# A change to a kernel

A Trainium2 kernel in raw Bass. Each change is traced through the code before it is run; then its result is given, and at the end why.

## The inputs

From the reference program:

~~~python
D_MODEL = 1024
BATCH = 1
SEQ = 256
DEPTH = 1
DEC_BATCH = 1
DEC_SEQ = 1024
PAST_LEN = 512
GRID_W = 64
HEAD_DIM = 64
ATTN_SCALE = HEAD_DIM ** -0.5
EPS = 1e-6
NA_HEADS = 8
NA_WIDTH = NA_HEADS * HEAD_DIM
NA_KH = 8
NA_KW = 16
NA_QCB = 16
NA_KCB = 32
NA_NCB = GRID_W // NA_QCB
WA_Q_HEADS = 8
WA_KV_HEADS = 2
WA_GROUP = WA_Q_HEADS // WA_KV_HEADS
WA_WIDTH = WA_Q_HEADS * HEAD_DIM
WA_KV_WIDTH = WA_KV_HEADS * HEAD_DIM
WINDOW = 128
WA_BLOCK = 128
ROPE_HALF = HEAD_DIM // 2
ROPE_BASE = 10000.0
IN_SPLITS = (NA_WIDTH, NA_WIDTH, NA_WIDTH, NA_WIDTH,
             WA_WIDTH, WA_KV_WIDTH, WA_KV_WIDTH, WA_WIDTH,
             D_MODEL, D_MODEL)
D_IN = 4 * NA_WIDTH + 2 * WA_WIDTH + 2 * WA_KV_WIDTH + 2 * D_MODEL
kernel_name = "hybrid_natten_swa_diffusion_step"
_drawn_inputs = setup_inputs
def setup_inputs(seed: int = 0) -> dict:
    key = jax.random.key(seed)
    ks = jax.random.split(key, 20)
    f32 = jnp.float32
    nrm = lambda k, shp, s: jax.random.normal(k, shp, f32) * s
    return {
        "x_prompt": nrm(ks[0], (BATCH, SEQ, D_MODEL), 1.0),
        "x_sample": nrm(ks[1], (DEC_BATCH, DEC_SEQ, D_MODEL), 1.0),
        "cache_a_k": nrm(ks[2], (DEC_BATCH, DEPTH, PAST_LEN, NA_HEADS, HEAD_DIM), 1.0),
        "cache_a_v": nrm(ks[3], (DEC_BATCH, DEPTH, PAST_LEN, NA_HEADS, HEAD_DIM), 1.0),
        "cache_b_k": nrm(ks[4], (DEC_BATCH, DEPTH, PAST_LEN, WA_KV_HEADS, HEAD_DIM), 1.0),
        "cache_b_v": nrm(ks[5], (DEC_BATCH, DEPTH, PAST_LEN, WA_KV_HEADS, HEAD_DIM), 1.0),
        "c": nrm(ks[6], (DEC_BATCH, D_MODEL), 1.0),
        "c_ctx": nrm(ks[7], (D_MODEL,), 1.0),
        "w_ada": nrm(ks[8], (DEPTH, D_MODEL, 3 * D_MODEL), D_MODEL ** -0.5),
        "b_ada": nrm(ks[9], (DEPTH, 3 * D_MODEL), 0.02),
        "w_in": nrm(ks[10], (DEPTH, D_MODEL, D_IN), D_MODEL ** -0.5),
        "rpb_a": nrm(ks[11], (DEPTH, NA_HEADS, 2 * NA_KH - 1, 2 * NA_KW - 1), 0.1),
        "sink_b": nrm(ks[12], (DEPTH, WA_Q_HEADS), 0.5),
        "w_br_a": nrm(ks[13], (DEPTH, NA_WIDTH, D_MODEL), NA_WIDTH ** -0.5),
        "w_br_b": nrm(ks[14], (DEPTH, WA_WIDTH, D_MODEL), WA_WIDTH ** -0.5),
        "w_out": nrm(ks[15], (DEPTH, D_MODEL, D_MODEL), D_MODEL ** -0.5),
        "final_norm_g": 1.0 + nrm(ks[16], (D_MODEL,), 0.02),
    }
def setup_inputs(seed=0):
    import zlib
    import numpy as np
    out = dict(_drawn_inputs(seed))
    spreads = {}
    factors = {'cache_a_k': 3.364,
     'cache_a_v': 3.015,
     'cache_b_k': 3.808,
     'cache_b_v': 3.406,
     'rpb_a': 64.0,
     'sink_b': 28.856,
     'final_norm_g': 8.197}
    for name, (base, spread) in spreads.items():
        noise = np.random.default_rng([zlib.crc32(name.encode()), seed]).standard_normal(out[name].shape)
        drawn = base * np.exp(spread * noise) if base else spread * noise
        out[name] = __import__('jax').numpy.asarray(drawn.astype(out[name].dtype))
    for name, factor in factors.items():
        out[name] = (out[name] * factor).astype(out[name].dtype)
    return out
~~~

## The kernel

This version passes the check below. Parts that the changes do not touch are left out, as marked.

~~~python
from contextlib import ExitStack
import numpy as np
import concourse.bass as bass
from concourse import mybir
F32 = mybir.dt.float32
F32R = mybir.dt.float32r
ALU = mybir.AluOpType
ACT = mybir.ActivationFunctionType
AX = mybir.AxisListType
P = 128
D = 1024
KD = D // P
LAT, PROMPT = 1024, 256
TOK = LAT + PROMPT
PAST = 512
HD = 64
# ... lines 17 to 28 left out
NB = KR * KC
# ... lines 30 to 34 left out
VH = 10
UNIT = 320
UNITS = TOK // UNIT
GROUPS = [(0, 512), (512, 512), (1024, 256)]
GATE_BLOCKS = 24
GPP = 3
STEPS = 10
# ... lines 42 to 44 left out
def split_mm(eng, out, lhs, rhs, n_k, begun=None):
    for k in range(n_k):
        for i, (a, b) in enumerate(((0, 0), (0, 1), (1, 0))):
            mm = eng.matmul(out, lhs(a, k), rhs(b, k), start=(k == 0 and i == 0), stop=(k == n_k - 1 and i == 2))
            if begun is not None and k == 0 and i == 0:
                mm.then_inc(begun, 1)
    return mm
def split(eng, hi, lo, src, one, hi_sem, hi_value, lo_sem):
    eng.tensor_tensor(hi, src, one[:, :].to_broadcast(list(src.shape)), ALU.mult).then_inc(hi_sem, 1)
    eng.wait_ge(hi_sem, hi_value)
    eng.tensor_tensor(lo, src, hi.bitcast(F32), ALU.subtract).then_inc(lo_sem, 1)
def startup(nc, io, hm, ident, wv, wkb):
    with ExitStack() as ctx:
        def sb(name, shape, dt=F32):
            return ctx.enter_context(nc.sbuf_tensor(name, shape, dt))
        def ps(name, shape):
            return ctx.enter_context(nc.psum_tensor(name, shape, F32))
        def sem(name):
            return nc.alloc_semaphore(name=name)
        XG = [(0, 4), (4, 4), (8, 2)]
        x4, x2 = sb("x4", [P, 2, 4, D]), sb("x2", [P, 2, D])
        wada = sb("wada", [P, 4, D])
        vraw = sb("vraw", [P, 2, VH * HD])
        h32 = sb("h32", [P, 2, 512])
        modrow = wada[0:2, 0:2, :].rearrange("p a b -> p (a b)")
        kraw = wada[:, 3, :]
        ccol = sb("ccol", [P, KD, 2])
        scol = sb("scol", [P, KD, 2])
# ... lines 73 to 79 left out
        one = sb("one", [P, 1])
        mod_ps = ps("mod_ps", [P, 4, 512])
        t_ps = ps("t_ps", [P, 2, 512])
# ... lines 83 to 89 stand in the diff
        sq_done, rms_done, rstd_done, xn_done, xt_done = (
            sem(n) for n in ("sq_done", "rms_done", "rstd_done", "xn_done", "xt_done"))
        h_done, hi_done, lo_done, v_hi, v_lo, k_hi, k_lo = (
# ... lines 93 to 98 stand in the diff
        def _(sp):
            def load_x(g):
                t0, n = XG[g]
# ... lines 102 to 138 stand in the diff
            act.activation(scol[:, :, :], ccol[:, :, :], ACT.Silu).then_inc(silu_done, 1)
            act.wait_ge(eps_set, 1)
            def norms(g):
                t0, n = XG[g]
                act.wait_ge(x_in[g], 16)
                for t in range(n):
                    if t0 + t > 0:
                        act.wait_ge(sq_done, t0 + t)
                    act.activation(junk[:, :], x(g)[:, t, :], ACT.Square, accum_out=ss[:, t0 + t:t0 + t + 1]
                                   ).then_inc(sq_done, 1)
                act.wait_ge(sq_done, t0 + n)
# ... lines 150 to 159 stand in the diff
                if i >= 2:
                    act.wait_ge(lo_done, i - 1)
# ... lines 162 to 164 left out
        @block.tensor
        def _(pe):
# ... lines 167 to 175 stand in the diff
            pe.wait_ge(mod_row, 1)
            for b in range(2 * KD):
                mm = pe.transpose(mod_ps[:, 0, 2 * b:2 * b + 2], modrow[:, b * P:(b + 1) * P], ident[0:2, 0:2])
            mm.then_inc(mod_t, 1)
            for i, (g, k) in enumerate(chunks):
# ... lines 181 to 183 left out
                for t in range(XG[g][1]):
                    mm = pe.transpose(t_ps[:, i % 2, t * P:(t + 1) * P], x(g)[:, t, k * P:(k + 1) * P], ident[:, :])
                mm.then_inc(xt_done, 1)
        @block.vector
        def _(dve):
            def normalise(g):
                t0, n = XG[g]
                dve.wait_ge(rms_done, g + 1)
                dve.reciprocal(rstd[:, t0:t0 + n], rms[:, t0:t0 + n]).then_inc(rstd_done, 1)
                dve.wait_ge(rstd_done, g + 1)
                for t in range(n):
# ... lines 195 to 201 stand in the diff
            dve.wait_ge(small_in, 32)
            for s in range(2):
                dve.tensor_tensor(modc[:, :, s], mod_ps[:, 0, 0:4 * KD].rearrange("p (b s) -> p b s", s=2)[:, :, s],
                                  bcol[:, :], ALU.add).then_inc(mod_c, 1)
            dve.wait_ge(mod_c, 2)
# ... lines 207 to 213 stand in the diff
                dve.tensor_copy(hm[:, 0, k, t0:t0 + n], h32[:, i % 2, 0:n]).then_inc(hi_done, 1)
                dve.wait_ge(hi_done, i + 1)
                dve.tensor_tensor(hm[:, 1, k, t0:t0 + n], h32[:, i % 2, 0:n], hm[:, 0, k, t0:t0 + n].bitcast(F32),
                                  ALU.subtract).then_inc(lo_done, 1)
SWAP16 = [(i + 16) % 32 for i in range(32)]
def values(nc, io, hm, wv, wkb, wq, craw):
    with ExitStack() as ctx:
        def sb(name, shape, dt=F32):
            return ctx.enter_context(nc.sbuf_tensor(name, shape, dt))
        def ps(name, shape):
            return ctx.enter_context(nc.psum_tensor(name, shape, F32))
        def sem(name):
            return nc.alloc_semaphore(name=name)
        vst = sb("vst", [P, 2, VH, 2 * HD], F32R)
        vout = sb("vout", [P, 2, VH * HD])
        kst = sb("kst", [P, 2, TOK], F32R)
        kout = sb("kout", [P, PROMPT])
        cos, sin = sb("cos_v", [P, LAT]), sb("sin_v", [P, LAT])
        raw, swp, rot = sb("raw_v", [P, 512]), sb("swp_v", [P, 512]), sb("rot_v", [P, 512])
# ... lines 233 to 246 stand in the diff
            sem(n) for n in ("k_raw", "k_swp", "k_cos", "k_sin", "k_rot", "kv_hi", "kv_lo", "k_copy", "k_out"))
        block = ctx.enter_context(nc.Block())
        TT = TOK // P
        NU = 2 * TT
        HW = VH * HD // 2
        @block.sync
        def _(sp):
            sp.dma_start(gcc[:, :, :], io["c_col"]).then_inc(small_in, 16)
# ... lines 255 to 260 stand in the diff
            load_gate_weights(1)
            sp.dma_start(craw[:, :], io["w_q"][0]).then_inc(q_in, 16)
            for t in range(TT):
# ... lines 264 to 269 stand in the diff
                if t * P >= LAT:
                    s = t - LAT // P
                    sp.wait_ge(v_copy, 2 * s + 2)
                    sp.dma_start(io["new_av"][s * P:(s + 1) * P, :], vout[:, s, 0:8 * HD]).then_inc(vo_out, 16)
# ... lines 274 to 285 stand in the diff
            sp.wait_ge(g_out, 16)
# ... lines 287 to 297 stand in the diff
                    if k == 0:
                        pe.wait_ge(silu_done, 1)
                    pe.wait_ge(wg_in[k % 2], 16 * (k // 2 + 1))
                    for c in range(2):
# ... lines 302 to 352 stand in the diff
                if g < 2:
                    dve.tensor_tensor(rot[:, :], raw[:, :], cos[:, t0:t0 + n], ALU.mult).then_inc(k_cos, 1)
                    dve.stream_shuffle(swp[:, :], raw[:, :], SWAP16).then_inc(k_swp, 1)
                    dve.wait_ge(k_sin, g + 1)
                    dve.wait_ge(k_cos, g + 1)
                    dve.tensor_tensor(rot[:, :], rot[:, :], swp[:, :], ALU.add).then_inc(k_rot, 1)
                    dve.wait_ge(k_rot, g + 1)
                else:
                    dve.tensor_copy(kout[:, :], rot[:, 0:n]).then_inc(k_copy, 1)
                dve.tensor_copy(kst[:, 0, t0:t0 + n], rot[:, 0:n]).then_inc(k_hi, 1)
# ... lines 363 to 368 stand in the diff
                              ).then_inc(g_row, 1)
def pairs(nc, io, hm, ident, wq, craw, branch):
    A = branch == "a"
    with ExitStack() as ctx:
        def sb(name, shape, dt=F32):
            return ctx.enter_context(nc.sbuf_tensor(f"{name}_{branch}", shape, dt))
        def ps(name, shape):
            return ctx.enter_context(nc.psum_tensor(f"{name}_{branch}", shape, F32))
        def sem(name):
            return nc.alloc_semaphore(name=f"{name}_{branch}")
        wkg = sb("wkg", [P, 2, 2, D], F32R)
        wraw = sb("wraw", [P, D])
# ... lines 381 to 393 left out
        one = sb("one", [P, 1])
# ... lines 395 to 399 left out
        if A:
# ... lines 401 to 404 left out
            kout = sb("kout", [P, PROMPT])
        else:
            band = sb("band", [P, 3, NB])
            cos, sin = sb("cos", [P, LAT]), sb("sin", [P, LAT])
            raw, swp, rot = sb("raw", [P, 512]), sb("swp", [P, 512]), sb("rot", [P, 512])
# ... lines 410 to 418 left out
        PROJ = 2 if A else 1
# ... lines 420 to 434 left out
        w_in, q_in = sem("w_in"), sem("q_in")
        craw_in, w_hi, w_lo = sem("craw_in"), sem("w_hi"), sem("w_lo")
# ... lines 437 to 481 left out
        def _(sp):
            with sp.Fori(0, PAIRS) as p:
# ... lines 484 to 506 left out
                else:
                    kv = p // 2
# ... lines 509 to 576 left out
        def _(pe):
            with pe.Fori(0, PAIRS) as p:
                pe.wait_ge(exp_done, p * 2 * STEPS)
                for n in range(NG):
                    i, g, bank = PROJECTED[n]
                    t0, tn = GROUPS[g]
# ... lines 583 to 587 left out
                    mm = split_mm(pe, s_ps[:, bank, 0:tn], lambda a, k: wt(i, a, k),
                                  lambda b, k: hm[:, b, k, t0:t0 + tn], KD, w_begun if n % 3 == 0 else None)
                    mm.then_inc(proj_done, 1)
                def unit(u):
                    i, t0 = PROJ + u // UNITS, (u % UNITS) * UNIT
                    if u % UNITS == 0:
                        pe.wait_ge(w_lo, p * TILES + i)
                    pe.wait_ge(g_done, p * GPP * UNITS + u)
                    mm = split_mm(pe, d_ps[:, 0:UNIT], lambda a, k: wt(i, a, k),
                                  lambda b, k: hm[:, b, k, t0:t0 + UNIT], KD, w_begun if u % UNITS == 0 else None)
                    mm.then_inc(d_done, 1)
# ... lines 599 to 608 left out
                def scores(s):
# ... lines 610 to 618 left out
                    for t in range(2):
                        if s < 2:
                            mm = score(s, t, s_ps[:, 2 * t, 0:PROMPT], lambda h, r: kk[r, h, LAT:TOK])
                            continue
                        score(s, t, s_ps[:, 2 * t + s % 2, :], lambda h, r: kc[r, h, :])
                        if A:
                            j = (s - 2) % 4
                            mm = score(s, t, near_bank(s, t),
                                       lambda h, r: grid(kk[r, h, :], 4 * t, KR, KC0[j], KC))
                        else:
                            w0 = min(max(s - 3, 0), 5) * P
                            mm = score(s, t, near_bank(s, t), lambda h, r: kk[r, h, w0:w0 + NB])
                    mm.then_inc(s_done, 1)
                def transposes(s, c):
# ... lines 633 to 637 left out
                    for b, (kb, t) in enumerate(chunk_blocks(s)[c]):
                        mm = pe.transpose(t_ps[:, n % 2, b * P:(b + 1) * P], probs_block(s, t, kb), ident[:, :])
                    mm.then_inc(t_done, 1)
                def weighted(s, half):
                    if s == 0:
                        pe.wait_ge(vw_in, (p + 1) * 16 * (17 if A else 2))
                    last_chunk = CHUNKS[s] if half or s < 2 else 2
                    pe.wait_ge(lo_done, p * NCHUNK + CHUNK0[s] + last_chunk)
                    if half == 0:
# ... lines 647 to 650 left out
                    elif half == 0:
# ... lines 652 to 660 left out
                    for n, (v, b0, c0, nb) in enumerate(work):
                        for part in range(2):
                            mm = pe.matmul(o_ps[:, c0 * P:(c0 + nb) * P], v, pt[:, part, b0 * P:(b0 + nb) * P],
                                           start=(half == 0 and n == 0 and part == 0),
                                           stop=((half == 1 or s < 2) and n == len(work) - 1 and part == 1),
                                           skip_group_check=True)
                    mm.then_inc(pvb_done if half else pva_done, 1)
                for s in range(STEPS + 1):
                    if s < STEPS:
# ... lines 670 to 684 stand in the diff
            if A:
                act.dma_start(rowm[:, :, :], io["rowmask"]).then_inc(const_in, 16)
# ... lines 687 to 692 left out
            with act.Fori(0, PAIRS) as p:
                act.wait_ge(craw_in, (p + 1) * 32)
                for h in range(2):
                    r0 = HD * h
                    act.activation(kc[r0:r0 + HD, h, :], craw[r0:r0 + HD, 0:PAST], ACT.Copy,
                                   scale=QSCALE if A else 1.0).then_inc(ckh, 1)
                act.activation(vc[:, :, :, 0:HD],
                               craw[:, PAST:PAST + 4 * CH * HD].rearrange("p (b h c) -> p b h c", h=CH, c=HD),
                               ACT.Copy).then_inc(cvh, 1)
                for n in range(NG):
                    _, g, bank = PROJECTED[n]
                    t0, tn = GROUPS[g]
                    tok, bank = slice(t0, t0 + tn), s_ps[:, bank, 0:tn]
                    act.wait_ge(proj_done, p * NG + n + 1)
                    if A and n < 3:
                        act.activation(tiled(q1[0:HD, 0, tok]), rows(bank[0:HD, :]), ACT.Copy).then_inc(xa, 1)
                        act.wait_ge(xd, p * 9 + 2 * n + 1)
                        act.activation(tiled(q1[0:HD, 1, tok]), rows(bank[HD:P, :]), ACT.Copy).then_inc(xa, 1)
                    elif A:
                        act.activation(kk[0:HD, 0, tok], bank[0:HD, :], ACT.Copy, scale=QSCALE).then_inc(xa, 1)
                    else:
# ... lines 714 to 717 left out
                        act.activation((rot if g == 2 else raw)[:, 0:tn], bank, ACT.Copy, scale=QSCALE).then_inc(r_raw, 1)
# ... lines 719 to 725 left out
                if A:
                    act.wait_ge(ko_done, p + 1)
                    act.dma_start(io["new_ak"][p], kout[:, :]).then_inc(ko_out, 16)
                def high(s, chunks):
                    for c in chunks:
                        n = CHUNK0[s] + c
                        cols = len(chunk_blocks(s)[c]) * P
                        act.wait_ge(t_done, p * NCHUNK + n + 1)
                        if c == 0:
                            act.wait_ge(pva_done, p * STEPS + s)
                        if c == 2:
                            act.wait_ge(pvb_done, p * (STEPS - 2) + s - 2)
                        act.activation(pt[:, 0, c * 512:c * 512 + cols], t_ps[:, n % 2, 0:cols], ACT.Copy
                                       ).then_inc(hi_done, 1)
# ... lines 740 to 757 left out
                def gate(u):
                    act.wait_ge(d_done, p * GPP * UNITS + u + 1)
                    act.wait_ge(g_out[u % 2], (p * (GPP * UNITS // 2) + u // 2) * 16)
                    act.activation(gst[:, u % 2, :], d_ps[:, 0:UNIT], ACT.Copy).then_inc(g_done, 1)
                    if u > 0:
                        gate_out(u - 1)
                def low_half(s):
# ... lines 765 to 768 left out
                    act.wait_ge(o_done, p * STEPS + s)
                    act.activation(otmp[:, :], o_ps[HD:P, 0:2 * P], ACT.Copy).then_inc(ot_done, 1)
# ... lines 771 to 784 stand in the diff
                act.dma_start(io["o_d"][p + base], ost[:, :]).then_inc(o_out, 16)
            act.wait_ge(g_out[0], PAIRS * GPP * UNITS // 2 * 16)
# ... lines 787 to 791 left out
        def _(dve):
# ... lines 793 to 796 left out
            with dve.Fori(0, PAIRS) as p:
                if not A:
                    dve.tensor_copy(nsk[:, :], nsink[:, bass.ds(p * 2, 2)]).then_inc(nsk_done, 1)
                for h in range(2):
                    r0, r1 = HD * h, HD * (1 - h)
                    dve.wait_ge(ckh, p * 2 + h + 1)
                    dve.scalar_tensor_tensor(out=kc[r1:r1 + HD, h, :], in0=craw[r0:r0 + HD, 0:PAST],
                                             scalar=QSCALE if A else 1.0, in1=kc[r0:r0 + HD, h, :].bitcast(F32),
                                             op0=ALU.mult, op1=ALU.subtract).then_inc(c_split, 1)
                dve.wait_ge(cvh, p + 1)
                dve.tensor_tensor(vc[:, :, :, HD:],
                                  craw[:, PAST:PAST + 4 * CH * HD].rearrange("p (b h c) -> p b h c", h=CH, c=HD),
                                  vc[:, :, :, 0:HD].bitcast(F32), ALU.subtract).then_inc(c_split, 1)
                for n in range(NG):
                    _, g, bank = PROJECTED[n]
                    t0, tn = GROUPS[g]
                    tok, bank = slice(t0, t0 + tn), s_ps[:, bank, 0:tn]
                    if A:
                        dve.wait_ge(proj_done, p * NG + n + 1)
                    if A and n < 3:
# ... lines 817 to 819 left out
                        dve.tensor_tensor(tiled(q2[0:HD, tok]), rows(bank[0:HD, :]), tiled(q1[0:HD, 0, tok]).bitcast(F32),
                                          ALU.subtract)
                        dve.wait_ge(xa, p * 9 + 2 * n + 2)
                        dve.wait_ge(xd, p * 9 + 2 * n + 1)
                        dve.tensor_tensor(tiled(q2[HD:P, tok]), rows(bank[HD:P, :]), tiled(q1[HD:P, 1, tok]).bitcast(F32),
                                          ALU.subtract).then_inc(x_used, 1)
                    elif A:
# ... lines 827 to 829 left out
                        if g == 2:
                            dve.wait_ge(ko_out, p * 16)
                            dve.tensor_copy(kout[:, :], bank).then_inc(ko_done, 1)
# ... lines 833 to 838 left out
                    else:
                        dve.wait_ge(r_raw, p * 3 + n + 1)
                        if g < 2:
                            dve.wait_ge(x_used, p * NG + n)
                            dve.tensor_tensor(rot[:, :], raw[:, :], cos[:, tok], ALU.mult).then_inc(r_cos, 1)
                            dve.stream_shuffle(swp[:, :], raw[:, :], SWAP16).then_inc(r_swp, 1)
# ... lines 845 to 848 left out
                            dve.tensor_tensor(rot[:, :], rot[:, :], swp[:, :], ALU.add).then_inc(r_rot, 1)
                            dve.wait_ge(r_rot, p * 2 + g + 1)
                        for h in range(2):
                            dve.tensor_copy(q1[HD:P, h, tok], rot[h * HD:(h + 1) * HD, 0:tn]).then_inc(xd, 1)
# ... lines 853 to 858 left out
                def low(s, chunks):
                    for c in chunks:
                        n = CHUNK0[s] + c
                        cols = len(chunk_blocks(s)[c]) * P
                        dve.wait_ge(hi_done, p * NCHUNK + n + 1)
                        dve.tensor_tensor(pt[:, 1, c * 512:c * 512 + cols], t_ps[:, n % 2, 0:cols],
                                          pt[:, 0, c * 512:c * 512 + cols].bitcast(F32), ALU.subtract).then_inc(lo_done, 1)
# ... lines 866 to 903 left out
                def normalise(s):
                    dve.wait_ge(exp_done, p * 2 * STEPS + 2 * s + 2)
                    if s > 0:
                        dve.wait_ge(p_done, p * 2 * STEPS + 2 * s)
                    if A:
                        dve.reciprocal(rden[:, :], den[:, :]).then_inc(r_done, 1)
                    else:
                        dve.wait_ge(esk_done, p * 2 * STEPS + 2 * s + 2)
                        dve.tensor_tensor(den2[:, :], den[:, :], esk[:, :], ALU.add).then_inc(den_done, 1)
                        dve.wait_ge(den_done, p * STEPS + s + 1)
                        dve.reciprocal(rden[:, :], den2[:, :]).then_inc(r_done, 1)
                    dve.wait_ge(r_done, p * STEPS + s + 1)
                    for t in range(2):
                        dve.tensor_scalar(probs_run(s, t), probs_run(s, t), rden[:, t:t + 1], None, ALU.mult
                                          ).then_inc(p_done, 1)
# ... lines 919 to 947 left out
def finish(nc, io):
    with ExitStack() as ctx:
        def sb(name, shape, dt=F32):
            return ctx.enter_context(nc.sbuf_tensor(f"{name}_f", shape, dt))
        def sem(name):
            return nc.alloc_semaphore(name=f"{name}_f")
        CT = 256
# ... lines 955 to 957 left out
        wb = sb("wb", [P, 2, KD, D], F32R)
        wo = sb("wo", [P, 2, KD, D], F32R)
# ... lines 960 to 962 left out
        tp = sb("tp", [P, 2, 2, CT])
        mg = sb("mg", [P, 2, KD, CT], F32R)
        x, y = sb("x", [P, 2, D]), sb("y", [P, 2, D])
        gate, gain = sb("gate", [P, D]), sb("gain", [P, D])
# ... lines 967 to 969 left out
        y_ps = ctx.enter_context(nc.psum_tensor("y_ps", [P, 2, D], F32))
        w_in = [sem(f"w_in{s}") for s in range(4)]
        w_hi, w_lo_dve, w_lo_pool = sem("w_hi"), sem("w_lo_dve"), sem("w_lo_pool")
# ... lines 973 to 975 left out
        sig_done, b_done, b_prod, summed, mg_hi, mg_lo = (
            sem(n) for n in ("sig", "b_done", "b_prod", "summed", "mg_hi", "mg_lo"))
# ... lines 978 to 981 left out
        block = ctx.enter_context(nc.Block())
        WT = 2 * KD
# ... lines 984 to 990 stand in the diff
            w = wb if m < KD else wo
            return w[:, 0, m % KD, :], w[:, 1, m % KD, :]
        def wait_split(eng, m):
            if m in DVE_TILES:
                eng.wait_ge(w_lo_dve, DVE_TILES.index(m) + 1)
            else:
                eng.wait_ge(w_lo_pool, POOL_TILES.index(m) + 1)
# ... lines 998 to 1003 left out
        def _(sp):
            def load_w(m):
# ... lines 1006 to 1008 left out
                sp.dma_start(raw_w(m), src).then_inc(w_in[m % 4], 16)
# ... lines 1010 to 1030 left out
            def body(i, first, last):
                for j in range(GSLOTS, KD):
                    if first:
# ... lines 1034 to 1036 left out
                if first:
                    load_w(WT - 2)
                    load_w(WT - 1)
                    sp.dma_start(gain[:, :], io["gain"].to_broadcast([P, D])).then_inc(gain_in, 16)
                if not last:
                    load_oz(i + 1, 0)
                    load_oz(i + 1, 1)
                for e in range(2):
                    src = io["x"][bass.ds(i * CT + e * P, P), :]
                    if first:
                        wait_split(sp, WT - 1 - e)
                        wait_split(sp, WT - 3 - e)
                    else:
                        sp.wait_ge(sq_done, i * 2 + e - 1)
                    sp.dma_start(x[:, e, :], src).then_inc(x_in[e], 16)
                stream = io["gate_d"][bass.ds(i // (LAT // CT), 1), :].to_broadcast([P, D])
                if not first:
                    sp.wait_ge(gated, i * 4)
                sp.dma_start(gate[:, :], stream).then_inc(gate_in, 16)
# ... lines 1056 to 1068 left out
        def _(act):
# ... lines 1070 to 1072 left out
            def high(m):
                act.wait_ge(w_in[m % 4], (m // 4 + 1) * 16)
                act.activation(parts(m)[0], raw_w(m), ACT.Copy).then_inc(w_hi, 1)
# ... lines 1076 to 1080 left out
            high(0)
            silu(0, 2)
            silu(0, 3)
            high(1)
            high(2)
            act.wait_ge(eps_set, 1)
            def body(i, first, last):
                sigmoid(i, 0)
# ... lines 1089 to 1099 stand in the diff
                for e in range(2):
                    act.wait_ge(res, i * 4 + 2 * e + 2)
                    act.activation(x[:, e, :], y[:, e, :], ACT.Square, accum_out=ss[:, e:e + 1]).then_inc(sq_done, 1)
                    act.wait_ge(sq_done, i * 2 + e + 1)
                    if not first:
                        act.wait_ge(r_done, i * 2 + e - 1)
                    act.activation(rms[:, e:e + 1], ss[:, e:e + 1], ACT.Sqrt, bias=epsc[:, 0:1], scale=1.0 / D
# ... lines 1107 to 1109 left out
        def _(pool):
            def og_low(i, n):
# ... lines 1112 to 1117 stand in the diff
            def body(i, first, last):
                for j in range(KD):
                    pool.wait_ge(b_prod, (i * KD + j) * 2 + 2)
                    pool.tensor_tensor(tp[:, j % 2, 0, :], tp[:, j % 2, 0, :], tp[:, j % 2, 1, :], ALU.add
                                       ).then_inc(summed, 1)
                    pool.wait_ge(mg_hi, i * KD + j + 1)
# ... lines 1124 to 1134 stand in the diff
            turns(pool, body)
        @block.tensor
        def _(pe):
            def body(i, first, last):
                for j in range(KD):
                    if first:
                        wait_split(pe, j)
                    for br in range(2):
                        if j == 0:
                            pe.wait_ge(og_lo, i * PIECES + 2 * br + 2)
                        if not (first and j < 2):
                            pe.wait_ge(b_prod, 2 * (i * KD + j - 2) + br + 1)
                        split_mm(pe, b_ps[:, j % 2, br, 0:CT],
                                 lambda a, k: wb[:, a, j, (4 * br + k) * P:(4 * br + k + 1) * P],
                                 lambda b, k: og[:, b, 4 * br + k, :], 4).then_inc(b_done, 1)
                for e in range(2):
                    for n in range(2):
                        if not first:
                            pe.wait_ge(gated, i * 4 + 2 * e + n - 3)
                        for k in range(KD):
                            if e == 0 and n == 0:
                                pe.wait_ge(mg_lo, i * KD + k + 1)
                                if first:
                                    wait_split(pe, KD + k)
                            for q, (a, b) in enumerate(((0, 0), (0, 1), (1, 0))):
                                mm = pe.matmul(y_ps[:, e, n * 512:(n + 1) * 512], mg[:, a, k, e * P:(e + 1) * P],
                                               wo[:, b, k, n * 512:(n + 1) * 512],
                                               start=(k == 0 and q == 0), stop=(k == KD - 1 and q == 2))
                        mm.then_inc(y_mm, 1)
            turns(pe, body)
        @block.vector
        def _(dve):
# ... lines 1167 to 1173 left out
                dve.tensor_copy(og[:, 0, 2 * n:2 * n + 2, :], oz[:, n % 2, 0, :, :]).then_inc(og_hi, 1)
            def low(m):
# ... lines 1176 to 1181 stand in the diff
            gate_o(0, 2)
            gate_o(0, 3)
            low(1)
            low(2)
            def body(i, first, last):
                for j in range(KD):
                    dve.wait_ge(sig_done, i * KD + j + 1)
                    if not (first and j < 2):
                        dve.wait_ge(mg_lo, i * KD + j - 1)
                    for br in range(2):
                        dve.wait_ge(b_done, (i * KD + j) * 2 + br + 1)
# ... lines 1193 to 1201 stand in the diff
                if first:
                    dve.wait_ge(gain_in, 16)
                dve.wait_ge(gate_in, (i + 1) * 16)
                for e in range(2):
                    dve.wait_ge(x_in[e], (i + 1) * 16)
                    if not first:
                        dve.wait_ge(y_out[e], i * 16)
                    for n in range(2):
                        half = slice(n * 512, (n + 1) * 512)
                        dve.wait_ge(y_mm, i * 4 + 2 * e + n + 1)
                        dve.tensor_tensor(y[:, e, half], y_ps[:, e, half], gate[:, half], ALU.mult).then_inc(gated, 1)
                        dve.wait_ge(gated, i * 4 + 2 * e + n + 1)
                        dve.tensor_tensor(y[:, e, half], y[:, e, half], x[:, e, half], ALU.add).then_inc(res, 1)
# ... lines 1215 to 1220 left out
def build(nc, io):
    before = nc.snapshot_sems()
    with ExitStack() as ctx:
        hm = ctx.enter_context(nc.sbuf_tensor("h", [P, 2, KD, TOK], F32R))
        ident = ctx.enter_context(nc.sbuf_tensor("ident_sb", [P, P], F32))
        wq = ctx.enter_context(nc.sbuf_tensor("wq", [P, 2, D], F32R))
        craw = ctx.enter_context(nc.sbuf_tensor("craw", [P, D], F32))
        with ExitStack() as first:
            wv = first.enter_context(nc.sbuf_tensor("wv", [P, 2, KD, VH * HD], F32R))
            wkb = first.enter_context(nc.sbuf_tensor("wkb", [P, 2, D], F32R))
            startup(nc, io, hm, ident, wv, wkb)
            values(nc, io, hm, wv, wkb, wq, craw)
        pairs(nc, io, hm, ident, wq, craw, "a")
        nc.clear_and_free_semaphores(nc.allocated_since(before))
        nc.all_engine_barrier()
        pairs(nc, io, hm, ident, wq, craw, "b")
    finish(nc, io)
def constants():
# ... lines 1239 to 1254 left out
    half = HD // 2
# ... lines 1256 to 1303 left out
    io = {}
# ... lines 1305 to 1307 left out
        io[name] = nc.dram_tensor(name, shape, F32, kind="Internal").ap()
    for name, shape in OUTS.items():
        io[name] = nc.dram_tensor(name, shape, F32, kind="ExternalOutput").ap()
# ... lines 1311 to 1317 left out
~~~

## The check

Each version is built for the chip and then run in the instruction-level simulator with its race detector on. The run must end, and the outputs must be finite and agree with the reference within bounds. A version can fail by a data race, a semaphore race, a deadlock, NaN or inf, wrong values, a read of memory that it has not written, or a refusal by the build. The simulator fills memory that was never written with NaN and refuses most reads of bytes that still belong to an earlier tile. The race detector takes semaphore waits and drains, with what follows from them, as order. Queue order serves between TensorE's matmuls and transposes, except in the row-tile case below; on another engine it does not order a compute instruction's write after an earlier compute instruction's read, whatever the distance. It also counts as data races, when nothing orders them, two engines on one PSUM bank and 32-partition quadrant, reads included; two matmuls from different row tiles of one tiling mode into one bank and quadrant; and two Pool instructions in which different Q7 cores both read or both write the same 16 partitions, the cores being counted from each operand's start partition. A wait on an engine's compute instruction covers its earlier compute instructions. Most reads of SBUF or PSUM bytes last written under another tensor's name are refused, padding included.

## Change 1, to the kernel above

~~~diff
--- before.py
+++ after.py
@@ -83,7 +83,7 @@
         junk = ps("junk", [P, D])
         small_in, ident_in, kraw_in, eps_set = sem("small_in"), sem("ident_in"), sem("kraw_in"), sem("eps_set")
         x_in = [sem(f"x_in{g}") for g in range(3)]
-        wada_in = [sem(f"wada_in{i}") for i in range(4)]
+        wada_in = [sem(f"wada_in{i}") for i in range(8)]
         vraw_in = [sem(f"vraw_in{i}") for i in range(2)]
         silu_done, wada_used, mod_row, mod_t, mod_c, mod_ready = (
             sem(n) for n in ("silu_done", "wada_used", "mod_row", "mod_t", "mod_c", "mod_ready"))
@@ -93,6 +93,8 @@
             sem(n) for n in ("h_done", "hi_done", "lo_done", "v_hi", "v_lo", "k_hi", "k_lo"))
         block = ctx.enter_context(nc.Block())
         chunks = [(g, k) for g in range(3) for k in range(KD)]
+        def wslot(i):
+            return wada[:, i % 8, :] if i % 8 < 4 else x4[:, 1, i % 8 - 4, :]
         def x(g):
             return x4[:, g, :, :] if g < 2 else x2
         @block.sync
@@ -102,37 +104,37 @@
                 sp.dma_start(x(g)[:, :, :], io["x"][t0 * P:(t0 + n) * P, :].rearrange("(t p) d -> p t d", p=P)
                              ).then_inc(x_in[g], 16)
             def load_wada(i):
-                if i >= 4:
-                    sp.wait_ge(wada_used, i - 3)
+                if i >= 8:
+                    sp.wait_ge(wada_used, i - 7)
                 k, half = i // 2, i % 2
-                sp.dma_start(wada[:, i % 4, :], io["w_ada"][k * P:(k + 1) * P, half * D:(half + 1) * D]
-                             ).then_inc(wada_in[i % 4], 16)
+                sp.dma_start(wslot(i), io["w_ada"][k * P:(k + 1) * P, half * D:(half + 1) * D]
+                             ).then_inc(wada_in[i % 8], 16)
             sp.dma_start(ccol[:, :, :], io["c_col"]).then_inc(small_in, 16)
             sp.dma_start(bcol[:, :], io["b_col"]).then_inc(small_in, 16)
             for i in range(2 * KD):
                 load_wada(i)
-                if i == KD:
+                if i == 10:
                     load_x(0)
             sp.dma_start(ident[:, :], io["ident"]).then_inc(ident_in, 16)
+            sp.wait_ge(wada_used, 2 * KD)
             load_x(1)
+            sp.dma_start(kraw, io["w_kb"]).then_inc(kraw_in, 16)
             for k in range(KD):
                 if k >= 2:
                     sp.wait_ge(v_lo, k - 1)
                 sp.dma_start(vraw[:, k % 2, :], io["w_v"][:, k, :]).then_inc(vraw_in[k % 2], 16)
                 if k == 2:
                     load_x(2)
-            sp.wait_ge(wada_used, 2 * KD)
-            sp.dma_start(kraw, io["w_kb"]).then_inc(kraw_in, 16)
         @block.gpsimd
         def _(pool):
             pool.memset(epsc[:, :], EPS).then_inc(eps_set, 1)
             pool.memset(one[:, :], 1.0).then_inc(eps_set, 1)
             pool.wait_ge(eps_set, 2)
+            pool.wait_ge(kraw_in, 16)
+            split(pool, wkb[:, 0, :], wkb[:, 1, :], kraw, one, k_hi, 1, k_lo)
             for k in range(KD):
                 pool.wait_ge(vraw_in[k % 2], 16 * (k // 2 + 1))
                 split(pool, wv[:, 0, k, :], wv[:, 1, k, :], vraw[:, k % 2, :], one, v_hi, k + 1, v_lo)
-            pool.wait_ge(kraw_in, 16)
-            split(pool, wkb[:, 0, :], wkb[:, 1, :], kraw, one, k_hi, 1, k_lo)
         @block.scalar
         def _(act):
             act.wait_ge(small_in, 32)
@@ -150,10 +152,11 @@
                 act.activation(rms[:, t0:t0 + n], ss[:, t0:t0 + n], ACT.Sqrt, bias=epsc[:, 0:1], scale=1.0 / D
                                ).then_inc(rms_done, 1)
             norms(0)
-            norms(1)
             act.wait_ge(mod_ready, 1)
             for i, (g, k) in enumerate(chunks):
-                if i == KD + 2:
+                if i == 4:
+                    norms(1)
+                if i == KD + 4:
                     norms(2)
                 n, stream = XG[g][1] * P, int(g == 2)
                 act.wait_ge(xt_done, i + 1)
@@ -167,9 +170,9 @@
             pe.wait_ge(silu_done, 1)
             for i in range(2 * KD):
                 k, half = i // 2, i % 2
-                pe.wait_ge(wada_in[i % 4], 16 * (i // 4 + 1))
+                pe.wait_ge(wada_in[i % 8], 16 * (i // 8 + 1))
                 for c in range(2):
-                    mm = pe.matmul(mod_ps[0:2, 2 * half + c, :], scol[:, k, :], wada[:, i % 4, c * 512:(c + 1) * 512],
+                    mm = pe.matmul(mod_ps[0:2, 2 * half + c, :], scol[:, k, :], wslot(i)[:, c * 512:(c + 1) * 512],
                                    start=(k == 0), stop=(k == KD - 1))
                 mm.then_inc(wada_used, 1)
             pe.wait_ge(ident_in, 16)
@@ -195,7 +198,6 @@
                     dve.tensor_scalar(x(g)[:, t, :], x(g)[:, t, :], rstd[:, t0 + t:t0 + t + 1], None, ALU.mult
                                       ).then_inc(xn_done, 1)
             normalise(0)
-            normalise(1)
             dve.wait_ge(wada_used, 2 * KD)
             dve.tensor_copy(modrow, mod_ps[0:2, :, :].rearrange("p a b -> p (a b)")).then_inc(mod_row, 1)
             dve.wait_ge(mod_t, 1)
@@ -207,7 +209,9 @@
             dve.tensor_copy(modf[:, 0:KD, :], modc[:, 0:KD, :]).then_inc(mod_c, 1)
             dve.tensor_scalar(modf[:, KD:, :], modc[:, KD:, :], 1.0, None, ALU.add).then_inc(mod_ready, 1)
             for i, (g, k) in enumerate(chunks):
-                if i == KD + 2:
+                if i == 4:
+                    normalise(1)
+                if i == KD + 4:
                     normalise(2)
                 t0, n = XG[g][0] * P, XG[g][1] * P
                 dve.wait_ge(h_done, i + 1)
@@ -233,14 +237,15 @@
         wgate = sb("wgate", [P, 2, D])
         gcc, gsc = sb("gcc", [P, KD, 2]), sb("gsc", [P, KD, 2])
         gb, grow = sb("gb", [2, D]), sb("grow", [2, D])
-        v_ps = ps("v_ps", [P, 4, 512])
+        v_ps = ps("v_ps", [P, 3, 512])
+        k_ps = ps("k_ps", [P, 3, 512])
         g_ps = ps("g_ps", [P, 2, 512])
         one = sb("one_v", [P, 1])
         ones_set, q_in, q_hi, q_lo = sem("v_ones"), sem("v_q_in"), sem("v_q_hi"), sem("v_q_lo")
         small_in, table_in, silu_done = sem("v_small_in"), sem("v_table_in"), sem("v_silu")
         wg_in = [sem(f"wg_in{i}") for i in range(2)]
         wg_used, g_row, g_out = sem("wg_used"), sem("g_row"), sem("g_out")
-        mm_done, v_hi, v_lo, v_copy = sem("v_mm"), sem("v_hi2"), sem("v_lo2"), sem("v_copy")
+        mm_done, k_mm, v_hi, v_lo, v_copy = sem("v_mm"), sem("v_k_mm"), sem("v_hi2"), sem("v_lo2"), sem("v_copy")
         v_out = [sem(f"v_out{i}") for i in range(2)]
         vo_out = sem("vo_out")
         k_raw, k_swp, k_cos, k_sin, k_rot, k_hi, k_lo, k_copy, k_out = (
@@ -255,6 +260,14 @@
             sp.dma_start(gb[:, :], io["b_gate"].to_broadcast([2, D])).then_inc(small_in, 16)
             sp.dma_start(cos[:, :], io["cos"]).then_inc(table_in, 16)
             sp.dma_start(sin[:, :], io["sin"]).then_inc(table_in, 16)
+            def store_k():
+                sp.wait_ge(k_copy, 1)
+                sp.dma_start(io["new_bk"], kout[:, :]).then_inc(k_out, 16)
+                sp.wait_ge(k_lo, 3)
+                for part in range(2):
+                    for kv in range(2):
+                        sp.dma_start(io["kb_d"][kv, part], kst[kv * HD:(kv + 1) * HD, part, :].bitcast(F32)
+                                     ).then_inc(k_out, 16)
             def load_gate_weights(k):
                 sp.dma_start(wgate[:, k % 2, :], io["w_ada"][k * P:(k + 1) * P, 2 * D:3 * D]).then_inc(wg_in[k % 2], 16)
             load_gate_weights(0)
@@ -264,6 +277,8 @@
                 sp.wait_ge(v_lo, 2 * t + 2)
                 sp.dma_start(io["v_d"][t * P:(t + 1) * P, :], vst[:, t % 2, :, :].rearrange("p h c -> p (h c)").bitcast(F32)
                              ).then_inc(v_out[t % 2], 16)
+                if t == 2:
+                    store_k()
                 if 2 <= t < KD:
                     sp.wait_ge(wg_used, t - 1)
                     load_gate_weights(t)
@@ -274,12 +289,6 @@
                     sp.dma_start(io["new_bv"][s * P:(s + 1) * P, :], vout[:, s, 8 * HD:]).then_inc(vo_out, 16)
             sp.wait_ge(g_row, 1)
             sp.dma_start(io["gate_d"], grow[:, :]).then_inc(g_out, 16)
-            sp.wait_ge(k_copy, 1)
-            sp.dma_start(io["new_bk"], kout[:, :]).then_inc(k_out, 16)
-            sp.wait_ge(k_lo, 3)
-            for part in range(2):
-                for kv in range(2):
-                    sp.dma_start(io["kb_d"][kv, part], kst[kv * HD:(kv + 1) * HD, part, :].bitcast(F32)).then_inc(k_out, 16)
             sp.wait_ge(v_out[0], 16 * (TT // 2))
             sp.wait_ge(v_out[1], 16 * (TT // 2))
             sp.wait_ge(vo_out, 64)
@@ -287,11 +296,14 @@
             sp.wait_ge(k_out, 80)
         @block.tensor
         def _(pe):
+            for g, (t0, n) in enumerate(GROUPS):
+                split_mm(pe, k_ps[:, g, 0:n], lambda a, k: wkb[:, a, k * P:(k + 1) * P],
+                         lambda b, k: hm[:, b, k, t0:t0 + n], KD).then_inc(k_mm, 1)
             for u in range(NU):
                 t, n = u // 2, u % 2
-                if u >= 4:
-                    pe.wait_ge(v_lo, u - 3)
-                split_mm(pe, v_ps[:, u % 4, 0:HW], lambda a, k: hm[:, a, k, t * P:(t + 1) * P],
+                if u >= 3:
+                    pe.wait_ge(v_lo, u - 2)
+                split_mm(pe, v_ps[:, u % 3, 0:HW], lambda a, k: hm[:, a, k, t * P:(t + 1) * P],
                          lambda b, k: wv[:, b, k, n * HW:(n + 1) * HW], KD).then_inc(mm_done, 1)
                 if n == 0 and 2 <= t < KD + 2:
                     k = t - 2
@@ -302,51 +314,37 @@
                         mm = pe.matmul(g_ps[0:2, c, :], gsc[:, k, :], wgate[:, k % 2, c * 512:(c + 1) * 512],
                                        start=(k == 0), stop=(k == KD - 1))
                     mm.then_inc(wg_used, 1)
-            for g, (t0, n) in enumerate(GROUPS):
-                u = NU + g
-                pe.wait_ge(v_lo, u - 3)
-                split_mm(pe, v_ps[:, u % 4, 0:n], lambda a, k: wkb[:, a, k * P:(k + 1) * P],
-                         lambda b, k: hm[:, b, k, t0:t0 + n], KD).then_inc(mm_done, 1)
         @block.scalar
         def _(act):
             act.wait_ge(small_in, 32)
             act.activation(gsc[:, :, :], gcc[:, :, :], ACT.Silu).then_inc(silu_done, 1)
+            for g, (t0, n) in enumerate(GROUPS):
+                act.wait_ge(k_mm, g + 1)
+                if g > 0:
+                    act.wait_ge(k_lo, g)
+                act.activation((rot if g == 2 else raw)[:, 0:n], k_ps[:, g, 0:n], ACT.Copy).then_inc(k_raw, 1)
             for u in range(NU):
                 t, n = u // 2, u % 2
                 act.wait_ge(mm_done, u + 1)
                 if t >= 2 and n == 0:
                     act.wait_ge(v_out[t % 2], 16 * (t // 2))
                 if t * P >= LAT:
-                    act.activation(vout[:, t - LAT // P, n * HW:(n + 1) * HW], v_ps[:, u % 4, 0:HW], ACT.Copy
+                    act.activation(vout[:, t - LAT // P, n * HW:(n + 1) * HW], v_ps[:, u % 3, 0:HW], ACT.Copy
                                    ).then_inc(v_copy, 1)
                 act.activation(vst[:, t % 2, 5 * n:5 * n + 5, 0:HD],
-                               v_ps[:, u % 4, 0:HW].rearrange("p (h c) -> p h c", c=HD), ACT.Copy).then_inc(v_hi, 1)
-            for g, (t0, n) in enumerate(GROUPS):
-                act.wait_ge(mm_done, NU + g + 1)
-                if g == 1:
-                    act.wait_ge(k_lo, 1)
-                if g == 2:
-                    act.wait_ge(k_lo, 2)
-                act.activation((rot if g == 2 else raw)[:, 0:n], v_ps[:, (NU + g) % 4, 0:n], ACT.Copy).then_inc(k_raw, 1)
+                               v_ps[:, u % 3, 0:HW].rearrange("p (h c) -> p h c", c=HD), ACT.Copy).then_inc(v_hi, 1)
         @block.gpsimd
         def _(pool):
             pool.memset(one[:, :], 1.0).then_inc(ones_set, 1)
             pool.wait_ge(ones_set, 1)
-            pool.wait_ge(q_in, 16)
-            split(pool, wq[:, 0, :], wq[:, 1, :], craw[:, :], one, q_hi, 1, q_lo)
             pool.wait_ge(table_in, 32)
             for g, (t0, n) in enumerate(GROUPS[:2]):
                 pool.wait_ge(k_swp, g + 1)
                 pool.tensor_tensor(swp[:, :], swp[:, :], sin[:, t0:t0 + n], ALU.mult).then_inc(k_sin, 1)
+            pool.wait_ge(q_in, 16)
+            split(pool, wq[:, 0, :], wq[:, 1, :], craw[:, :], one, q_hi, 1, q_lo)
         @block.vector
         def _(dve):
-            for u in range(NU):
-                t, n = u // 2, u % 2
-                hi = vst[:, t % 2, 5 * n:5 * n + 5, 0:HD]
-                dve.wait_ge(v_hi, u + 1)
-                dve.tensor_tensor(vst[:, t % 2, 5 * n:5 * n + 5, HD:],
-                                  v_ps[:, u % 4, 0:HW].rearrange("p (h c) -> p h c", c=HD), hi.bitcast(F32),
-                                  ALU.subtract).then_inc(v_lo, 1)
             dve.wait_ge(table_in, 32)
             for g, (t0, n) in enumerate(GROUPS):
                 dve.wait_ge(k_raw, g + 1)
@@ -363,6 +361,13 @@
                 dve.wait_ge(k_hi, g + 1)
                 dve.tensor_tensor(kst[:, 1, t0:t0 + n], rot[:, 0:n], kst[:, 0, t0:t0 + n].bitcast(F32), ALU.subtract
                                   ).then_inc(k_lo, 1)
+            for u in range(NU):
+                t, n = u // 2, u % 2
+                hi = vst[:, t % 2, 5 * n:5 * n + 5, 0:HD]
+                dve.wait_ge(v_hi, u + 1)
+                dve.tensor_tensor(vst[:, t % 2, 5 * n:5 * n + 5, HD:],
+                                  v_ps[:, u % 3, 0:HW].rearrange("p (h c) -> p h c", c=HD), hi.bitcast(F32),
+                                  ALU.subtract).then_inc(v_lo, 1)
             dve.wait_ge(small_in, 32)
             dve.wait_ge(wg_used, KD)
             dve.tensor_tensor(grow[:, :], g_ps[0:2, :, :].rearrange("p a b -> p (a b)"), gb[:, :], ALU.add
@@ -670,15 +675,16 @@
                         scores(s)
                     if s >= 4:
                         weighted(s - 2, 1)
+                    if s == STEPS:
+                        unit(s)
                     if s > 0:
                         for c in range(min(2, CHUNKS[s - 1])):
                             transposes(s - 1, c)
-                    unit(s)
+                    unit(s if s < STEPS else s + 1)
                     if s > 0:
                         for c in range(2, CHUNKS[s - 1]):
                             transposes(s - 1, c)
                         weighted(s - 1, 0)
-                unit(STEPS + 1)
                 weighted(STEPS - 1, 1)
         @block.scalar
         def _(act):
@@ -771,14 +777,15 @@
                 for s in range(STEPS + 1):
                     if s >= 2:
                         low_half(s - 2)
+                    if s == STEPS:
+                        gate(s)
                     if s > 0:
                         high(s - 1, range(min(2, CHUNKS[s - 1])))
                     if s < STEPS:
                         exps(s)
-                    gate(s)
+                    gate(s if s < STEPS else s + 1)
                     if s > 0:
                         high(s - 1, range(2, CHUNKS[s - 1]))
-                gate(STEPS + 1)
                 gate_out(STEPS + 1)
                 low_half(STEPS - 1)
                 act.wait_ge(o_done, (p + 1) * STEPS)
@@ -984,7 +991,7 @@
         DVE_TILES = [m for m in range(WT) if m < KD or m % 2 == 0]
         POOL_TILES = [m for m in range(WT) if m not in DVE_TILES]
         AHEAD = 3
-        EXTRA = [[3], [4], [5], [6], [7, 8], [9, 10], [11, 12], [13, 14, 15]]
+        EXTRA = [[3], [4], [5], [6], [7], [8, 9], [10, 11], [12, 13], [14, 15]]
         def raw_w(m):
             return (x, y)[m % 4 // 2][:, m % 2, :]
         def parts(m):
@@ -1089,11 +1096,14 @@
                 for j in range(KD):
                     if j + 1 < KD:
                         sigmoid(i, j + 1)
-                    act.wait_ge(summed, i * KD + j + 1)
-                    act.activation(mg[:, 0, j, :], tp[:, j % 2, 0, :], ACT.Copy).then_inc(mg_hi, 1)
                     if first:
                         for m in EXTRA[j]:
                             high(m)
+                    act.wait_ge(summed, i * KD + j + 1)
+                    act.activation(mg[:, 0, j, :], tp[:, j % 2, 0, :], ACT.Copy).then_inc(mg_hi, 1)
+                if first:
+                    for m in EXTRA[KD]:
+                        high(m)
                 if not last:
                     for n in range(PIECES):
                         silu(i + 1, n)
@@ -1112,6 +1122,12 @@
                 pool.wait_ge(og_hi, i * PIECES + n + 1)
                 pool.tensor_tensor(og[:, 1, 2 * n:2 * n + 2, :], oz[:, n % 2, 0, :, :],
                                    og[:, 0, 2 * n:2 * n + 2, :].bitcast(F32), ALU.subtract).then_inc(og_lo, 1)
+            def lows(j):
+                for m in EXTRA[j]:
+                    if m in POOL_TILES:
+                        pool.wait_ge(w_hi, m + 1)
+                        hi, lo = parts(m)
+                        pool.tensor_tensor(lo, raw_w(m), hi.bitcast(F32), ALU.subtract).then_inc(w_lo_pool, 1)
             pool.memset(epsc[:, :], EPS).then_inc(eps_set, 1)
             for n in range(PIECES):
                 og_low(0, n)
@@ -1124,11 +1140,9 @@
                     pool.tensor_tensor(mg[:, 1, j, :], tp[:, j % 2, 0, :], mg[:, 0, j, :].bitcast(F32), ALU.subtract
                                        ).then_inc(mg_lo, 1)
                     if first:
-                        for m in EXTRA[j]:
-                            if m in POOL_TILES:
-                                pool.wait_ge(w_hi, m + 1)
-                                hi, lo = parts(m)
-                                pool.tensor_tensor(lo, raw_w(m), hi.bitcast(F32), ALU.subtract).then_inc(w_lo_pool, 1)
+                        lows(j)
+                if first:
+                    lows(KD)
                 if not last:
                     for n in range(PIECES):
                         og_low(i + 1, n)
@@ -1176,6 +1190,10 @@
                 dve.wait_ge(w_hi, m + 1)
                 hi, lo = parts(m)
                 dve.tensor_tensor(lo, raw_w(m), hi.bitcast(F32), ALU.subtract).then_inc(w_lo_dve, 1)
+            def lows(j):
+                for m in EXTRA[j]:
+                    if m in DVE_TILES:
+                        low(m)
             gate_o(0, 0)
             gate_o(0, 1)
             low(0)
@@ -1193,9 +1211,9 @@
                         dve.tensor_tensor(tp[:, j % 2, br, :], b_ps[:, j % 2, br, 0:CT], gt[:, j % GSLOTS, br, :], ALU.mult
                                           ).then_inc(b_prod, 1)
                     if first:
-                        for m in EXTRA[j]:
-                            if m in DVE_TILES:
-                                low(m)
+                        lows(j)
+                if first:
+                    lows(KD)
                 if not last:
                     for n in range(PIECES):
                         gate_o(i + 1, n)
~~~

### Trace

1. The diff, in order.
- Startup: `wada_in` grows to 8. `wslot` adds four slots in `x4[:, 1]`. `load_x(1)` and the `kraw` load move behind `wada_used` 16. Pool splits `wkb` first. `norms(1)`/`normalise(1)` move to i == 4, and those for group 2 to i == 12.
- Values: `v_ps` has 3 banks, `k_ps` 3, new semaphore `k_mm`. The K projection goes first on PE, ACT and DVE, `store_k` goes to t == 2, and the Pool q split goes last.
- Pairs: at s == STEPS, `unit(10)`/`gate(10)` come before the transposes/`high`, and `unit(11)`/`gate(11)` between them.
- Finish: `EXTRA` has nine lists. ACT `high` runs before the `summed` wait. `lows(j)` runs on Pool and DVE, with `lows(KD)` after the loop.

2. Startup slots. Load 0 goes to `wada[:, 0]`, load 4 to `x4[:, 1, 0]`, load 8 back to `wada[:, 0]` after `wada_used` 1, and load 15 to `x4[:, 1, 3]` after 8. PE waits for `wada_in[i % 8]` at 16*(i // 8 + 1), so load 15 needs 32. Could `load_x(1)` overwrite live weights? `sp.wait_ge(wada_used, 2 * KD)` stands in front of it, and that also covers `kraw` in `wada[:, 3]`. `modrow` occupies slots 0 and 1 only, and DVE writes it after `wada_used` 16.

3. Startup order. ACT at i == 4 needs `x_in[1]`, which SP issues without needing anything from the chunk loop. DVE reaches `normalise(1)` at i == 4 and waits for `rms_done` 2, which ACT gives before its chunk 4. PE needs normalised group 1 from i == 8. Group 2 is loaded after `v_lo` 1, for which Pool needs only `kraw_in` and `vraw_in`; SP issues `kraw` before `vraw`. No cycle shows. `junk` 2 + `t_ps` 2 + `mod_ps` 4 banks are unchanged.

4. Values, K part. 3 + 3 + 2 = 8 banks. ACT writes `raw` for g = 1 after `k_lo` 1 and `rot` for g = 2 after `k_lo` 2. DVE's g = 1 write of `rot` follows `k_raw` 2, which follows `k_lo` 1, so the earlier read is ordered by semaphores. Pool serves `k_sin` before waiting for q, and the tables are loaded by SP up front. The matmul writes all of `k_ps[:, g, 0:n]` that ACT reads.

5. Values, V part. At u = 3 PE needs `v_lo` 1, the DVE read of unit 0 in bank 0. At u = 19 it needs 17, unit 16 in bank 1 (19 % 3 = 1, 16 % 3 = 1). ACT's reads precede `v_hi`, which precedes `v_lo`, so both readers are finished. `store_k` at t == 2 waits on `k_copy` and `k_lo`, both finished on DVE before any `v_lo`. The total is five stores, 80, matching `k_out`. Gate weights for k = 2 are requested after `wg_used` 1, given at PE t = 2, while PE wants them at t = 4.

6. Pairs, s = 10. PE: `weighted(8, 1)`, `unit(10)` (needs `g_done` 10 from `gate(9)`), transposes of chunks 0 and 1, then `unit(11)` (needs 11). ACT: `low_half(8)`, `gate(10)`, `high(9, 0..1)`, `gate(11)`. `gate(10)` needs only `unit(10)`. `high(9, ...)` needs transposes ahead of `unit(11)`. `gate(11)` needs `g_out[1]` to count `gate_out(9)`, issued inside `gate(10)`. The count is still 12 units, and the twelve gates keep their order. Some waits of `low_half` and `transposes` are left out, but nothing printed closes a loop.

7. Finish, deadlock question. ACT at j = 7 blocks on tile 13 before `mg_hi` 8. Slot 1 of the raw buffers must be free of tile 9, split by Pool in `lows(5)`, already behind. Tile 12 needs tile 8, DVE `lows(5)`. Tiles 14 and 15 need 10 and 11, from `lows(6)`. `load_w`'s own wait is left out. Four slots make m - 4 the tile whose bytes are overwritten. `b_prod` for step j needs `mg_lo` only of step j - 2. No cycle appears in the printed lines.

8. Finish, who still reads the raw slots when x is loaded? `raw_w(m)` is `(x, y)[m % 4 // 2][:, m % 2, :]`: tile 12 is `x[:, 0]`, 13 is `x[:, 1]`, 14 is `y[:, 0]`, 15 is `y[:, 1]`. SP in the first body, e = 0, waits `wait_split(sp, WT - 1 - e)` = 15 and `wait_split(sp, WT - 3 - e)` = 13, then DMAs into `x[:, 0]`. The wait for 12 comes at e = 1 only, after that DMA. Tiles 13 and 15 are odd and at least 8, so both are Pool tiles, while tile 12 is a DVE tile. Something transitive has to cover the DVE read `dve.tensor_tensor(lo, raw_w(m), ...)` of tile 12.

9. Before the change, tile 12 was in `EXTRA[6]`, so DVE did `low(12)` before its products for j = 7. Pool's tile 13 was in `EXTRA[7]`, reached only after `pool.wait_ge(b_prod, 16)`. So 13 split implied `b_prod` 16, which implied `low(12)` finished, and e = 0 was covered.

10. After the change `EXTRA[7]` is `[12, 13]`. DVE issues both `b_prod` increments for j = 7, then `low(12)`. Pool, after `b_prod` 16, `mg_hi` 8 and `w_hi` 14, splits 13, then 15 in `lows(8)` after `w_hi` 16. `w_hi` comes from ACT, whose waits are `w_in` and `summed` 8, and `summed` 8 rests on `b_prod` 16. That covers ACT's read of tile 12 but not DVE's.

11. Does another SP wait cover it? `load_w(14)` and `load_w(15)` reuse the bytes of 10 and 11; DVE's 10 is before 12. `load_oz(1, ...)` reuses slots last read by the opening pieces, far earlier. `gt` slot reuse needs at most early `b_prod`. The lines inside `load_w` and `load_oz` are unseen, but their bytes call for nothing as late as `low(12)`. The DMA for x therefore has no order after DVE's read of `x[:, 0]`.

12. For e = 1, tile 13 was already waited for at e = 0, so that load is safe. `y` is written by DVE after its own lows and after PE matmuls needing all splits via `wait_split(pe, KD + k)`. `lows(KD)` covers 14 and 15, so all sixteen tiles are split, and the order inside `DVE_TILES` and `POOL_TILES` is ascending.

13. Weighing: startup, values and pairs hold in what is printed. The fault is the tile-12 read on DVE against the SP write into `x[:, 0]`, once ordered through `b_prod` and now not. Values might come out right by timing, yet the detector goes by order, so a data race is the forecast. The remaining doubt is an unseen wait in `load_w` or `load_oz`.

Verdict before the run: it fails with a data race (chance of passing: 8 in 100).

### Result

The version failed with a data race.

~~~text
RaceCondition: Single-core race (core 0)
WRITE(x_f) without proper synchronization with prior op READ(x_f) which is DVE instruction #1436, but this WRITE is only synchronized with DVE instructions through #1435. The current op is SDMA packets on HWDGE queue of SP (qSPDynamicHW) engines 0,1,2,3,4,5,6,7,8,9,10,11,12,13,14,15 (#253 on engine 0).
Prior Instruction I-7827 : DVE TensorTensor wait:S[w_hi_f]>=13 out=[dt.float32r@wo_f_set+12288:[[16384, 128], [1, 1024]]] in=[dt.float32@x_f_set:[[2048, 128], [1, 1024]], dt.float32@wo_f_set+4096:[[16384, 128], [1, 1024]]] op=AluOpType.subtract  update:S[w_lo_dve_f]++1
Current Instruction I-6063 :  SP DMACopy wait:S[w_lo_pool_f]>=3 out=[dt.float32@x_f_set:[[2048, 128], [1, 1024]]] in=[dt.float32@in_x_set:[[1024, 128], [1, 1024]]] queue=qSPDynamicHW mode=Copy oob_is_err=True cce_op=AluOpType.bypass single_packet=False ant_dge_precooked=True  update:S[x_in0_f]+=16
~~~

## Trying a fix

Steps 8 to 11 found this: read I-7827, DVE #1436 with `w_hi_f`>=13, is `low(12)`; write I-6063, waiting `w_lo_pool_f`>=3 for tile 13, loads `x[:, 0]` and covers DVE only through #1435. Each x load must wait for its own slot's last tile, 12 + e.

~~~diff
--- before.py
+++ after.py
@@ -1053,5 +1053,5 @@
                     if first:
                         wait_split(sp, WT - 1 - e)
-                        wait_split(sp, WT - 3 - e)
+                        wait_split(sp, WT - 4 + e)
                     else:
                         sp.wait_ge(sq_done, i * 2 + e - 1)
~~~

SP now waits for tile 12 before `x[:, 0]` and tile 13 before `x[:, 1]`; each split follows its `w_hi`, so ACT's read is covered too. The waits on 15 and 14 stay. `low(12)` needs tile 12 loaded and the products of j = 7, nothing from the x load, so no cycle appears. No count or space changes. The remaining risk is a later race that this one hid, perhaps in a left-out line. Chance of passing: 90 in 100.

The patched version passed the check.

With the wait on tile 12 in front of the load of `x[:, 0]`, the check reports nothing more; the patched version was not run on a chip. The patch cures the fault and gives up nothing of the change. For e = 1 the new wait adds no order: the kept wait on 15, Pool count 4, already covers tile 13, count 3. The kept waits on 15 and 14 name slots of `y`.

## Why change 1 failed

The deciding rule comes from the check: semaphore waits and what follows from them count as order. Before the change, `low(12)` stood ahead of DVE's products for j = 7, so Pool's count for tile 13 implied it. The Trainium skill's architecture overview calls unsynchronised access to the same memory a real hazard. A late `low(12)` on a chip would compute from x data; how often is not run.

The trace in hindsight. The forecast was right. Step 8 found the pair, and steps 9 and 10 decided it by comparing what tile 13 implied under the old and the new `EXTRA`. Step 11 rested on the left-out waits of `load_w` and of the loads around it, and step 13 kept that doubt. The message settles it: no unseen wait covers `low(12)`. Step 1 is loose on `kraw`: its load stood behind `wada_used` 16 before the change too, and only moves ahead of the `vraw` loads. Step 6 is wrong that `gate(10)` needs only `unit(10)`: it also waits for `g_out[0]`, for stores up to that of `gate_out(8)`, which `gate(9)` calls, so no loop follows. Step 6 rested on left-out lines of `low_half` and `transposes`, and step 7 on those of `load_w`. The patched version, which differs only in the SP wait, shows that startup, values, pairs and the finish order meet the check.

To carry over. When work is moved between steps of a schedule shared by several engines, take each buffer reuse that waits on a neighbour's counter and check that this counter, with the other waits in front of the reuse, still implies that every earlier access of the buffer, on whichever engine, has finished.
